# A change to a kernel

A Trainium2 kernel in raw Bass. Each change is traced through the code before it is run; then its result is given, and at the end why.

## The inputs

From the reference program:

~~~python
D_MODEL = 2048
BATCH = 1
SEQ = 256
DEPTH = 2
W_CONV = D_MODEL // 2
HEAD_DIM = 64
N_Q_HEADS = (D_MODEL // 2) // HEAD_DIM
N_KV_HEADS = N_Q_HEADS // 4
GQA_GROUP = N_Q_HEADS // N_KV_HEADS
W_ATT = N_Q_HEADS * HEAD_DIM
W_KV = N_KV_HEADS * HEAD_DIM
W_MIX = W_CONV + W_ATT
IN_SPLITS = [W_CONV, W_CONV, W_CONV, W_ATT, W_KV, W_KV, W_ATT]
W_IN = sum(IN_SPLITS)
CONV_WIDTH = 31
CONV_PAD = CONV_WIDTH // 2
WINDOW = 128
BLK = 128
NUM_BUCKETS = 32
MAX_DISTANCE = 128
PLE_DIM = 256
EPS = 1e-6
NEG = -1e30
N_MIXERS = 2
BLOCK = 128
NEG_INF = -1e30
RMS_EPS = 1e-6
FOX_HEAD_DIM = 64
FOX_HEADS = D_MODEL // FOX_HEAD_DIM
FOX_WIDTH = FOX_HEADS * FOX_HEAD_DIM
FOX_IN = 4 * FOX_WIDTH + FOX_HEADS
SWA_HEAD_DIM = 64
SWA_Q_HEADS = D_MODEL // SWA_HEAD_DIM
SWA_KV_HEADS = SWA_Q_HEADS // 8
SWA_GROUP = SWA_Q_HEADS // SWA_KV_HEADS
SWA_WINDOW = 128
SWA_WIDTH = SWA_Q_HEADS * SWA_HEAD_DIM
SWA_KV_WIDTH = SWA_KV_HEADS * SWA_HEAD_DIM
ROPE_THETA = 500000.0
def setup_inputs(seed=0):
    out = dict(first_inputs(seed))
    for name, value in second_inputs(seed + 1).items():
        if name != "x":
            out[name + "_2"] = value
    return out
def setup_inputs(seed=0):
    import zlib
    import numpy as np
    out = dict(_drawn_inputs(seed))
    spreads = {}
    factors = {'norm_g': 5.873,
     'conv_b': 4.519,
     'cln_g': 7.49,
     'cln_b': 8.0,
     'sink': 8.0,
     'pe_g': 4.456,
     'norm_g_2': 6.484,
     'swa_sinks_2': 35.066,
     'final_g_2': 7.501}
    for name, (base, spread) in spreads.items():
        noise = np.random.default_rng([zlib.crc32(name.encode()), seed]).standard_normal(out[name].shape)
        drawn = base * np.exp(spread * noise) if base else spread * noise
        out[name] = __import__('jax').numpy.asarray(drawn.astype(out[name].dtype))
    for name, factor in factors.items():
        out[name] = (out[name] * factor).astype(out[name].dtype)
    return out
~~~

## The kernel

This version passes the check below. Parts that the changes do not touch are left out, as marked.

~~~python
from contextlib import ExitStack, contextmanager
import numpy as np
import concourse.bass as bass
from concourse import mybir
F32 = mybir.dt.float32
F32R = mybir.dt.float32r
ALU = mybir.AluOpType
ACT = mybir.ActivationFunctionType
AX = mybir.AxisListType
P = 128
S = 256
D = 2048
KT = D // P
NB = S // P
CH = 512
CT = CH // P
RING = 4
PK = 2
PIECES = KT // PK
AHEAD = 3
HD = 64
GH = CH // HD
QSCALE = float(HD) ** -0.5
EPS = 1e-6
NEG = -1e30
WC = 1024
CC = WC // P
TAPS = 31
PAD = TAPS // 2
SP_ = S + 2 * PAD
NDVE = CC
GAINS = 5
CONSTS = 9
REL = 512
# ... lines 35 to 37 left out
C_VAL, C_GLU, C_Z, C_Q, C_KV, C_GATE = 0, 2, 4, 6, 8, 9
PER = {
    "fox": dict(
        act_step=8, att_done=8, bias_in=48, dve_step=16, gate_act=1, gemm_done=32, gemm_free=4,
# ... lines 42 to 45 left out
        act_step=9, att_done=8, dve_step=19, gate_act=1, gemm_done=16, gemm_free=2, keys_in=48,
# ... lines 47 to 58 left out
    def inc(self, name, by=1):
        self.n[name] = self.n.get(name, 0) + by
        self.latest = name
        return self.sems[name], by
    def dma(self, name):
        self.n[name] = self.n.get(name, 0) + 16
        return self.sems[name], 16
    def again(self, name, back=0):
# ... lines 67 to 73 left out
    def see(self, name, by=1):
        self.skip(name, by)
        return self.again(name)
    def own(self):
        return self.again(self.latest)
    def skip(self, name, by=1):
        self.n[name] = self.n.get(name, 0) + by
    @contextmanager
    def loop(self, eng, name, turns):
        before = dict(self.n)
# ... lines 84 to 93 left out
def spread(ap, at, n):
    dims = [list(d) for d in ap.ap]
    dims.insert(1 + at, [0, n])
    return bass.AP(tensor=ap.tensor, offset=ap.offset, ap=dims)
def row_to_partitions(ap, n):
    return bass.AP(tensor=ap.tensor, offset=ap.offset, ap=[[0, n]] + [list(d) for d in ap.ap])
def two_blocks(nc, x, p, norm_g, w_in, conv_w, conv_b, cln_g, cln_b, sink, rel_bias, w_out, w_pe, pe_g,
               w_pg, final_g, norm_g_2, fox_w_in_2, fox_b_f_2, fox_w_out_2, swa_w_in_2, swa_sinks_2,
               swa_w_out_2, final_g_2, ident_c, tri_c, onehot_c, band_c, masks_c, rope_c, rot_c, out):
    depth = w_in.shape[0]
    per_layer = 11 + 4 + 4 + 4
    with ExitStack() as ctx:
        def sb(name, shape, dt=F32):
# ... lines 107 to 119 left out
        kk = sb("kk", [2, 2 * S])
        v = sb("v", [NB, CH])
        gate = sb("gate", [CT, S])
        pt = sb("pt", [2, 4 * P])
        turned = sb("turned", [CT, S])
        glu = sb("glu", [CC, SP_])
        cacc = sb("cacc", [CC, S])
# ... lines 127 to 132 left out
        rs = sb("rs", [S + NB])
        rs2 = sb("rs2", [S + NB])
        diag = sb("diag", [NB, P])
        diag2 = sb("diag2", [NB, P])
        mean = sb("mean", [S])
        gains = sb("gains", [8, KT])
        both_gains = sb("both_gains", [KT])
        cw = sb("cw", [CC, depth, TAPS])
        cvec = sb("cvec", [3, depth, CC])
# ... lines 142 to 151 left out
        masks = cacc[:, 3, :]
        bf = cacc[0:FH, 2, P:P + 1]
# ... lines 154 to 162 stand in the diff
        G = [bank("g0", 2), bank("g1", 2)]
        SB = bank("scores")
        TB = bank("weights_t")
        OB = bank("att_out")
        MB = bank("misc")
# ... lines 168 to 170 left out
        ck_d = nc.dram_tensor("ck_scratch", [FH, S], F32, kind="Internal").ap()
# ... lines 172 to 185 left out
        sems["gemm_done"] = sems["w_used"]
# ... lines 187 to 191 left out
        win = w_in.rearrange("l (k p) n -> p l k n", p=P)
        wout = w_out.rearrange("l (k p) n -> p l k n", p=P)
        wpe = w_pe.rearrange("l (k p) n -> p l k n", p=P)
# ... lines 195 to 202 stand in the diff
        def _(sp):
            t = Tally(sems, PER)
            piece = [0]
            def load(src):
                slot = piece[0] % RING
                piece[0] += 1
                t.skip("w_split")
# ... lines 210 to 216 stand in the diff
                        before[n]()
                    load(w(PK * i, PK * i + PK, col))
# ... lines 219 to 222 left out
                def go():
                    cols = slice(g * CH, (g + 1) * CH)
                    sp.dma_start(u[:, :].rearrange("p (b d) -> p b d", b=NB)[:, :, cols],
                                 x[0].rearrange("(b p) d -> p b d", p=P)[:, :, cols]).then_inc(*t.dma(f"x_in{g}"))
                return go
            for l in range(depth):
# ... lines 229 to 232 left out
                def bias0():
                    sp.wait_ge(*t.again("rel_out"))
                    sp.sem_inc(sems["waited"], 1)
                    sp.wait_ge(*t.again("maxed"))
                    sp.sem_inc(sems["waited"], 1)
                    bias(0)
                def bias1():
                    sp.wait_ge(*t.see("maxed"))
# ... lines 241 to 246 stand in the diff
                        before = {g: x_part(g) for g in range(4)}
                    if n == 4:
# ... lines 249 to 260 stand in the diff
                return lambda a, b, c: fin[:, a:b, bass.ds(g * CH + part * D, CH)] if not isinstance(g, int) \
                    else fin[:, a:b, g * CH + part * D:g * CH + part * D + CH]
            def fox_attention(g):
                def fox_bias():
                    sp.wait_ge(*t.again("ck_out"))
# ... lines 266 to 324 left out
        def _(pe):
# ... lines 326 to 497 left out
            for l in range(depth):
# ... lines 499 to 510 left out
                def ln_sum(n):
                    def go():
# ... lines 513 to 519 stand in the diff
                            pe.wait_ge(*t.again("t_free"))
                            for b in range(NB):
# ... lines 522 to 534 stand in the diff
                def values1(g):
                    return lambda j, kb: v[:, kb, (2 * g + j // 4) * HD:(2 * g + j // 4 + 1) * HD]
                def keys_there():
# ... lines 538 to 564 stand in the diff
            A, B = XY if depth % 2 == 0 else XY[::-1]
            chunk("T", A, 0, ready=True, work={11: [stats(2)], 15: [spread_rs((diag, diag2))]})
            slot = piece[0] % RING
# ... lines 568 to 649 left out
        ue = u[:, :].rearrange("p (k s) -> p k s", k=KT)
# ... lines 651 to 653 left out
        def _(dve):
            t = Tally(sems, PER)
            def split():
                if not t.loops and t.n["w_split"] >= RING + TOTAL:
                    return
                slot = t.n["w_split"] % RING
                dve.wait_ge(*t.see("w_rounded"))
                dve.tensor_tensor(w_lo[:, slot, :], stage[:, slot, :], w_hi[:, slot, :].bitcast(F32), ALU.subtract).then_inc(*t.inc("w_split"))
            def chunk(hooks=None, pieces=PIECES):
                for i in range(pieces):
# ... lines 664 to 672 stand in the diff
            def scaled(dst, k=1.0):
                def how(g):
                    dve.wait_ge(*t.own())
                    dve.scalar_tensor_tensor(out=dst, in0=g, scalar=k, in1=spread(rs[:, 0:S], 0, CT),
                                                op0=ALU.mult, op1=ALU.mult).then_inc(*t.inc("gemm_free"))
                return how
            def keys_values():
                def how(g):
                    dve.wait_ge(*t.own())
                    dve.tensor_tensor(kk[:, 0, :].rearrange("p (j s) -> p j s", j=2), g[:, 0:2, :],
                                         spread(rs[:, 0:S], 0, 2), ALU.mult).then_inc(*t.inc("dve_step"))
                    for b in range(NB):
                        dve.tensor_scalar(v[:, b, 0:S], g[:, 2 + b, :], rs[:, S + b:S + b + 1], None, ALU.mult).then_inc(*t.inc("gemm_free" if b else "dve_step"))
                return how
            def var():
                def go():
                    dve.wait_ge(*t.see("stat_done"))
                    dve.wait_ge(*t.own())
                    dve.tensor_scalar(rs[:, S:], MB[:, 0:NB], 1.0 / D, EPS, ALU.mult, ALU.add).then_inc(*t.inc("var_ready"))
                return go
# ... lines 693 to 702 left out
                    dve.tensor_tensor(s_[:, 0:2, :], s_[:, 0:2, :], s_[:, 2:4, :], ALU.add).then_inc(*t.inc("dve_step"))
# ... lines 704 to 707 left out
                        dve.tensor_tensor(s_[:, 0, :], s_[:, 0, :], s_[:, 1, :], ALU.add).then_inc(*t.inc("dve_step"))
# ... lines 709 to 742 left out
                    dve.tensor_tensor(top[:, :, :], mx[:, :, :], s8, ALU.max).then_inc(*t.inc("dve_step"))
                    dve.wait_ge(*t.own())
                    dve.tensor_scalar(nbias[:, :, :], top[:, :, :], -1.0, None, ALU.mult).then_inc(*t.inc("dve_step"))
# ... lines 746 to 754 left out
                        dve.tensor_tensor(d, d, es[:, 4 * lot:4 * lot + 4, :], ALU.add).then_inc(*t.inc("dve_step"))
# ... lines 756 to 772 left out
            def low_of(src, dst_hi, dst_lo):
                def go():
                    dve.wait_ge(*t.see("y_rounded"))
                    dve.tensor_tensor(dst_lo, src, dst_hi.bitcast(F32), ALU.subtract).then_inc(*t.inc("operand_ready"))
                return go
# ... lines 778 to 790 left out
                dve.tensor_copy(cvec[:, :, :, :], MB[:, 0:3 * depth * CC].rearrange("p (a l c) -> p a l c", a=3, l=depth)).then_inc(*t.inc("dve_step"))
# ... lines 792 to 794 left out
                dve.tensor_tensor(relt, SB[0:16, :], band, ALU.add).then_inc(*t.inc("rel_bias_done"))
                dve.tensor_tensor(both_gains[:, :], gains[:, 4, :], gains[:, 5, :], ALU.mult).then_inc(*t.inc("dve_step"))
                t.skip("glu_zeroed")
            def gain_of(n):
                return lambda k: both_gains[:, k:k + 1] if n == 4 else gains[:, n, k:k + 1]
            XY = ((a_hi, a_lo), (b_hi, b_lo))
# ... lines 801 to 805 left out
            low(XY[0], 0, gain_of(0))()
            split()
# ... lines 808 to 869 stand in the diff
                    def bias_there():
                        dve.wait_ge(*t.see("bias_in", 16))
                    hooks = {k: [] for k in (2, 3, 5, 6)}
                    for j in range(GH):
# ... lines 874 to 928 stand in the diff
                    def go():
                        dve.wait_ge(*t.own())
                        for k in range(4 * g, 4 * g + 4):
# ... lines 932 to 942 stand in the diff
                        dve.wait_ge(*t.see("gemm_free"))
                        dve.wait_ge(*t.own())
                        dve.tensor_tensor(gate[:, :, :], gate[:, :, :], ue[:, 4 * g:4 * g + 4, :], ALU.mult).then_inc(*t.inc("dve_step"))
                        dve.wait_ge(*t.own())
# ... lines 947 to 953 stand in the diff
                for g in range(3):
                    chunk({1: [add_e(g)], 3: [add_squares(g, i, sums) for i in range(sums)], 5: [low((b_hi_, b_lo_), g, next_gain)]})
                tail = {0: [add_e(3)], 2: [low((b_hi_, b_lo_), 3, next_gain)], 3: [add_squares(3, i, sums) for i in range(sums)]}
            A, B = XY if depth % 2 == 0 else XY[::-1]
            def gained(g):
                def go():
                    for k in range(4 * g, 4 * g + 4):
                        dve.scalar_tensor_tensor(out=h[:, k, :], in0=h[:, k, :], scalar=gains[:, 4, k:k + 1], in1=rs2[:, 0:S],
                                                 op0=ALU.mult, op1=ALU.mult).then_inc(*t.inc("dve_step"))
# ... lines 963 to 966 left out
                dve.tensor_scalar(rs2[:, S:], MB[:, 0:NB], 1.0 / D, EPS, ALU.mult, ALU.add).then_inc(*t.inc("dve_step"))
                dve.tensor_scalar(rs[:, S:], MB[:, NB:2 * NB], 1.0 / D, None, ALU.mult).then_inc(*t.inc("dve_step"))
# ... lines 969 to 971 left out
                dve.tensor_tensor(rs[:, S:], rs[:, S:], mx[:, 0, :], ALU.mult).then_inc(*t.inc("dve_step"))
# ... lines 973 to 978 left out
                dve.tensor_copy(rs2[:, 0:S], MB[:, S:2 * S]).then_inc(*t.inc("dve_step"))
# ... lines 980 to 987 left out
                dve.tensor_tensor(lf_rows, OB[0:FH, 0:S], rs[0:FH, 0:S], ALU.mult).then_inc(*t.inc("dve_step"))
                dve.wait_ge(*t.see("consts2_in", 16 * 5))
                dve.wait_ge(*t.own())
                dve.tensor_scalar(lf_rows, lf_rows, bf, None, ALU.add).then_inc(*t.inc("dve_step"))
# ... lines 992 to 994 left out
                dve.tensor_scalar(lf_rows, lf_rows, 0.0, None, ALU.min).then_inc(*t.inc("dve_step"))
# ... lines 996 to 1004 left out
                dve.tensor_copy(ck[:, :, 0, :], OB[:, 0:NB * FH].rearrange("p (b h) -> p b h", b=NB)).then_inc(*t.inc("dve_step"))
# ... lines 1006 to 1017 left out
                    dve.tensor_tensor(top[:, :, :], mx[:, :, :], cq, ALU.add).then_inc(*t.inc("dve_step"))
# ... lines 1019 to 1035 left out
                def how(acc):
                    dve.wait_ge(*t.own())
                    d = h[:, 4 * g:4 * g + 4, :]
                    dve.tensor_tensor(d, d, acc, ALU.add).then_inc(*t.inc("gemm_free"))
# ... lines 1040 to 1055 left out
                    dve.tensor_tensor(x_, x_, spread(rope[:, 0, :], 0, n), ALU.mult).then_inc(*t.inc("dve_step"))
# ... lines 1057 to 1080 left out
                def go():
                    for k in range(4 * g, 4 * g + 4):
                        dve.tensor_scalar(h[:, k, :], h[:, k, :], gains[:, 7, k:k + 1], None, ALU.mult).then_inc(*t.inc("h_new" if k % 4 == 3 else "dve_step"))
# ... lines 1084 to 1099 left out
        def _(act):
            t = Tally(sems, PER)
            def fetch(dst, src, name):
                act.dma_start(dst, src).then_inc(*t.dma(name))
            def rounded():
# ... lines 1105 to 1111 stand in the diff
            def chunk(hooks=None, pieces=PIECES):
                for i in range(pieces):
                    rounded()
                    for step in (hooks or {}).get(i, ()):
                        step()
            def f_(out, in_, func, name="act_step", **kw):
                return act.activation(out, in_, func, **kw).then_inc(*t.inc(name))
            def high(dst, g, gain):
                def go():
                    for k in range(4 * g, 4 * g + 4):
                        f_(dst[0][:, k, :], h[:, k, :], ACT.Copy, "x_rounded", scale=gain(k))
                return go
            def square(g, src, first=True):
                def go():
                    act.wait_ge(*t.again("ssq_done", 1))
                    f_((gate, turned)[g % 2][:, :, :], src[:, 4 * g:4 * g + 4, :], ACT.Square, "sq_done")
                    t.skip("ssq_done")
                return go
# ... lines 1130 to 1139 left out
            def gain_of(n):
                return lambda k: both_gains[:, k:k + 1] if n == 4 else gains[:, n, k:k + 1]
# ... lines 1142 to 1158 left out
                def go():
                    for j in heads_:
                        act.wait_ge(*t.see("pt_done"))
                        act.copy(pt[:, j % 2, 0:n], (TB, SB)[j % 2][:, 0:n]).then_inc(*t.inc("t_free"))
                return go
            def gate_silu(chunks):
                def go():
                    act.wait_ge(*t.see("gemm_free", chunks))
                    f_(gate[:, :, :], gate[:, :, :], ACT.Silu, "gate_act")
                return go
            def high_of(src, dst, event, n=1):
                def go():
                    act.wait_ge(*t.see(event, n))
                    act.copy(dst, src).then_inc(*t.inc("y_rounded"))
                return go
# ... lines 1174 to 1197 left out
            h_wait()
            high(XY[0], 1, gain_of(0))()
            rounded()
# ... lines 1201 to 1217 stand in the diff
                def swap_keys():
                    act.wait_ge(*t.see("gemm_free"))
                    for a, b in ((0, HD), (HD, 0)):
                        fetch(kk[a:a + HD, 1, :], kk[b:b + HD, 0, :], "keys_swapped")
# ... lines 1222 to 1238 stand in the diff
                        act.wait_ge(*t.again("gemm_free"))
# ... lines 1240 to 1249 stand in the diff
                       3: [copy_turned("full", (0, 1))], 4: [copy_turned("full", (2, 3))],
                       5: [copy_turned("full", (4, 5))], 6: [copy_turned("full", (6, 7))]})
                chunk({0: [gate_silu(3)], 1: [high_of(gate[:, :, :], B[0][:, 8:12, :], "mb_free")],
                       7: [exps("full", (0, 1))]})
# ... lines 1254 to 1266 stand in the diff
                def gate_sig(c):
                    src = g4((p1, p0)[c % 2])
                    def go():
                        act.wait_ge(*t.see("gemm_done", PIECES))
# ... lines 1271 to 1274 left out
                    return go
# ... lines 1276 to 1283 stand in the diff
                tail = {0: [gate_sig(3)], 1: [h_wait, high(B, 3, next_gain)], 2: [squares(3)]}
            A, B = XY if depth % 2 == 0 else XY[::-1]
# ... lines 1286 to 1353 left out
        def _(pool):
# ... lines 1355 to 1361 left out
            def inverse_root(x_, diagonal, event, name):
                pool.wait_ge(*t.see(event))
# ... lines 1364 to 1374 stand in the diff
            for x_ in (rs2[:, S:], rs[:, S:]):
                pool.tensor_tensor(x_, x_, spread(minus_half[:, 0], 0, NB), ALU.pow).then_inc(*t.inc("pool_step"))
            pool.wait_ge(*t.own())
            pool.tensor_tensor(rs[:, S:], rs[:, S:], rs2[:, S:], ALU.mult).then_inc(*t.inc("pool_step"))
# ... lines 1379 to 1405 left out
    onehot = ((np.arange(buckets)[:, None] == bucket[None, :]) & inside[None, :]).astype(f32)
    band = np.broadcast_to(np.where(inside, 0.0, NEG).astype(f32), (16, REL)).copy()
# ... lines 1408 to 1423 left out
def kernel(**inputs):
# ... lines 1425 to 1429 left out
    for name, a in given:
        arrays[f"in_{name}_dram"] = a
        args.append(nc.dram_tensor(f"in_{name}_dram", a.shape, mybir.dt.from_np(a.dtype), kind="ExternalInput").ap())
    args.append(nc.dram_tensor("out_0_dram", (1, S, D), F32, kind="ExternalOutput").ap())
# ... lines 1434 to 1436 left out
~~~

## The check

Each version is built for the chip and then run in the instruction-level simulator with its race detector on. The run must end, and the outputs must be finite and agree with the reference within bounds. A version can fail by a data race, a semaphore race, a deadlock, NaN or inf, wrong values, a read of memory that it has not written, or a refusal by the build. The simulator fills memory that was never written with NaN and refuses most reads of bytes that still belong to an earlier tile.

## Change 1, to the kernel above

~~~diff
--- before.py
+++ after.py
@@ -154,9 +154,9 @@
         lf_rows, lf_scratch = cacc[0:FH, 6, :], cacc[0:FH, 7, :]
         nck = cacc[0:FH, 5, :]
         tri = cacc[:, 4, :]
-        flat = glu[:, :, :].rearrange("p c s -> p (c s)")
-        onehot, relt, band = flat[0:32, 0:REL], flat[0:16, REL:2 * REL], flat[0:16, 2 * REL:3 * REL]
-        relb = flat[0:32, 3 * REL:3 * REL + 16]
+        onehot, relt, band = kk[0:32, 0, :], kk[0:16, 1, :], v[0:16, 0, :]
+        relb = v[0:32, 1, 0:16]
+        z = [b[:, :, :].rearrange("p a (j s) -> p (a j) s", s=S) for b in (v, kk)]
         vec_rows = cacc[:, 0, 0:P]
         cvec_rows = cacc[0:3 * depth * CC, 1, 0:P]
         conv_rows = cacc[0:depth * TAPS, 2:6, :].rearrange("p a b -> p (a b)")
@@ -195,8 +195,10 @@
         wpg = w_pg.rearrange("l (k p) n -> p l k n", p=P)
         fin, fout = rows(fox_w_in_2[0]), rows(fox_w_out_2[0])
         sin_, sout = rows(swa_w_in_2[0]), rows(swa_w_out_2[0])
-        ORDER = (C_VAL, C_GLU, C_VAL + 1, C_GLU + 1, C_KV, C_Q, C_Q + 1, C_GATE, C_GATE + 1, C_Z, C_Z + 1)
-        WOUT1 = (4, 5, 6, 7, 0, 1, 2, 3)
+        ORDER = (None, None, None, None, C_KV, C_Q, C_Q + 1, C_GATE, C_GATE + 1, C_Z, C_Z + 1)
+        ATT_HALF, CONV_HALF = (4, 5, 6, 7), (0, 1, 2, 3)
+        HP = PIECES // 2
+        LAYER_PIECES = 11 * PIECES + 4 + 8 * PIECES
         INORDER = tuple(range(PIECES))
         block = ctx.enter_context(nc.Block())
         @block.sync
@@ -210,7 +212,12 @@
                 sp.wait_ge(*t.again("w_split", RING))
                 sp.sem_inc(sems["waited"], 1)
                 dst = stage[:, slot, 0:int(np.prod(src.shape[1:]))]
-                sp.dma_start(dst.rearrange("p (k n) -> p k n", k=src.shape[1]), src).then_inc(*t.dma(f"w_loaded{slot}"))
+                dst = dst.rearrange("p (k n) -> p k n", k=src.shape[1])
+                if len(src.shape) == 4:
+                    for i in range(2):
+                        sp.dma_start(dst[:, :, i * S:(i + 1) * S], src[:, :, i, :]).then_inc(*t.dma(f"w_loaded{slot}"))
+                else:
+                    sp.dma_start(dst, src).then_inc(*t.dma(f"w_loaded{slot}"))
             def chunk(w, col, order=INORDER, before=None):
                 for n, i in enumerate(order):
                     if before and n in before:
@@ -241,6 +248,7 @@
                     sp.sem_inc(sems["waited"], 1)
                     bias(1)
                 wi = lambda a, b, c: win[:, l, a:b, c * CH:(c + 1) * CH]
+                vg = win[:, l, :, 0:2 * WC].rearrange("p k (h n c) -> p k h n c", h=2, c=S)
                 for n, c in enumerate(ORDER):
                     before = None
                     if l == 0 and n == 0:
@@ -249,12 +257,16 @@
                         before = {0: bias0}
                     if n == 7:
                         before = {4: bias1}
-                    chunk(wi, c, before=before)
+                    if n < 4:
+                        chunk(lambda a, b, n: vg[:, a:b, :, n, :], n, before=before)
+                    else:
+                        chunk(wi, c, before=before)
                 t.skip("maxed")
                 for c in range(4):
                     load(wpe[:, l, :, c * CH:(c + 1) * CH])
-                for c in range(4):
-                    chunk(lambda a, b, c: wout[:, l, a:b, c * CH:(c + 1) * CH], c, WOUT1)
+                for half_ in (ATT_HALF, CONV_HALF):
+                    for c in range(4):
+                        chunk(lambda a, b, c: wout[:, l, a:b, c * CH:(c + 1) * CH], c, half_)
                 for c in range(4):
                     chunk(lambda a, b, c: wpg[:, l, a:b, c * CH:(c + 1) * CH], c)
             def fox_part(part, g):
@@ -513,7 +525,8 @@
                         pe.wait_ge(*t.see("ln_sum"))
                         if n == 0:
                             pe.wait_ge(*t.again(misc_reader[0]))
-                            misc_reader[0] = "ln_used"
+                            misc_reader[0] = "ln_centred"
+                            t.skip("ln_centred", 2)
                             mm = pe.matmul(MB[:, 0:S], ones[:, :], mean[:, :], start=True, stop=True)
                         else:
                             pe.wait_ge(*t.again("s_free"))
@@ -522,13 +535,12 @@
                                 mm = pe.matmul(SB[:, S + b:S + b + 1], mean[:, b * P:(b + 1) * P], ones[:, 0:1],
                                                start=b == 0, stop=True, skip_group_check=True)
                         mm.then_inc(*t.inc("ln_bc"))
-                        t.skip("ln_used")
                     return go
                 def ln_spread():
                     pe.wait_ge(*t.see("ln_pow"))
                     pe.matmul(SB[:, 0:S], ones[:, :], diag2[:, :, :].rearrange("p b s -> p (b s)"), start=True,
                                     stop=True).then_inc(*t.inc("ln_spread"))
-                    t.skip("ln_scaled")
+                    t.skip("ln_scaled", 2)
                 keys = lambda j: kk[half(j):half(j) + HD, 0 if (j // 4) % 2 == j % 2 else 1, :]
                 def keys1(g):
                     return lambda j: keys(j)[:, g * S:(g + 1) * S]
@@ -538,27 +550,26 @@
                     taken()
                     pe.wait_ge(*t.see("keys_swapped", 32))
                 p0, p1 = flip, 1 - flip
-                chunk("T", A, p0, ready=True, work={0: [turn_x(2)], 3: [turn_x(3)], 11: [turn_consts]} if l == 0 else None)
-                chunk("T", A, p1, work={2: [stats()], 7: [spread_rs()]})
+                chunk("T", A, p0, ready=True, work={13: [stats()]} | ({0: [turn_x(2)], 3: [turn_x(3)], 11: [turn_consts]} if l == 0 else {}))
+                chunk("T", A, p1, work={1: [spread_rs()]})
                 chunk("T", A, p0)
                 chunk("T", A, p1, work={2: [turn_p]})
                 chunk("KV", A, p0)
                 chunk("T", A, p1)
-                if l == 0:
-                    pe.wait_ge(*t.again("rel_bias_done"))
                 chunk("T", A, p0, work=score_slots("full", keys1(0), 3, 3, keys_there))
                 chunk("T", A, p1, work=heads("full", values1(0), 6))
                 chunk("T", A, p0, work=score_slots("full", keys1(1), 3, 3, taken))
-                work = heads("full", values1(1), 6)
-                work[9] = [ln_sum(0)]
-                chunk("T", A, p1, work=work)
-                chunk("T", A, p0, work={9: [ln_sum(1)], 12: [ln_spread]})
+                chunk("T", A, p1, work=heads("full", values1(1), 6))
+                chunk("T", A, p0)
                 pe.wait_ge(*t.again("p_split"))
                 for c in range(4):
                     chunk("T", (pe_hi, pe_lo), (p1, p0)[c % 2], pieces=1)
                 for c in range(4):
-                    chunk("T", B, (p1, p0)[c % 2], ready=c == 0, order=WOUT1,
-                          work={4: [stats()], 9: [spread_rs()]} if c == 2 else None)
+                    chunk("T", B, (p1, p0)[c % 2], ready=c == 0, order=ATT_HALF, pieces=HP,
+                          work={2: {2: [ln_sum(0)]}, 3: {1: [ln_sum(1)], 5: [ln_spread]}}.get(c))
+                for c in range(4):
+                    chunk("T", B, (p1, p0)[c % 2], ready=c == 0, order=CONV_HALF, pieces=HP,
+                          work={1: [stats()], 6: [spread_rs()]} if c == 2 else None)
                 for c in range(4):
                     chunk("T", A, (p1, p0)[c % 2], ready=c == 0)
                 t.skip("h_new", 4)
@@ -664,9 +675,9 @@
                     split()
                     for step in (hooks or {}).get(i, ()):
                         step()
-            def evac(parity, how):
-                def go():
-                    dve.wait_ge(*t.see("gemm_done", PIECES))
+            def evac(parity, how, pieces=PIECES):
+                def go():
+                    dve.wait_ge(*t.see("gemm_done", pieces))
                     dve.wait_ge(*t.again("gemm_free"))
                     how(g4(parity))
                 return go
@@ -808,62 +819,74 @@
             split()
             low(XY[0], 1, gain_of(0))()
             split()
-            tail = {0: [x_new(2)], 1: [x_new(3), low(XY[0], 2, gain_of(0))], 2: [low(XY[0], 3, gain_of(0))],
-                    3: [add_squares(0)], 4: [add_squares(1)], 5: [add_squares(2)], 6: [add_squares(3)], 7: [consts]}
+            tail = {0: [x_new(2)], 1: [x_new(3), low(XY[0], 2, gain_of(0))], 2: [low(XY[0], 3, gain_of(0)), add_squares(0)],
+                    3: [add_squares(1)], 4: [add_squares(2)], 5: [add_squares(3)], 6: [consts]}
             for l in range(depth):
                 (a_hi_, a_lo_), (b_hi_, b_lo_) = (XY, XY[::-1])[l % 2]
                 p0, p1 = l % 2, 1 - l % 2
-                def glu_mul(s):
+                def val_glu(n):
+                    def how(g):
+                        dve.wait_ge(*t.own())
+                        for d, src, event in ((glu[:, 2 * n:2 * n + 2, PAD:PAD + S], g[:, 0:2, :], "dve_step"),
+                                              (gate[:, 2 * (n % 2):2 * (n % 2) + 2, :], g[:, 2:4, :], "gemm_free")):
+                            dve.scalar_tensor_tensor(out=d, in0=src, scalar=1.0, in1=spread(rs[:, 0:S], 0, 2),
+                                                     op0=ALU.mult, op1=ALU.mult).then_inc(*t.inc(event))
+                    return how
+                def glu_mul(n):
                     def go():
                         dve.wait_ge(*t.see("gate_act"))
                         dve.wait_ge(*t.own())
-                        d = glu[:, 4 * s:4 * s + 4, PAD:PAD + S]
-                        dve.tensor_tensor(d, d, gate[:, :, :], ALU.mult).then_inc(*t.inc("glu_done"))
+                        d = glu[:, 2 * n:2 * n + 2, PAD:PAD + S]
+                        dve.tensor_tensor(d, d, gate[:, 2 * (n % 2):2 * (n % 2) + 2, :], ALU.mult).then_inc(*t.inc("glu_done"))
                         dve.wait_ge(*t.own())
                     return go
-                TURNS = ((0, 1), (2, 3), (4, 5), (6, 7))
+                PAIRS = CC // 2
+                def ln_add(i):
+                    for n, c in enumerate((2 * i, 2 * i + 1)):
+                        if i == 0 and n == 0:
+                            continue
+                        dve.wait_ge(*t.own())
+                        dve.tensor_tensor(mean[:, :], cacc[:, 0, :] if i == 0 else mean[:, :], cacc[:, c, :], ALU.add).then_inc(
+                            *t.inc("ln_sum" if c == CC - 1 else "dve_step"))
+                    dve.wait_ge(*t.own())
                 def taps(first, n):
                     def go():
                         for m in range(first, first + n):
-                            at = 0
-                            for group in TURNS:
-                                if m < at + len(group) * TAPS:
-                                    k, c = divmod(m - at, len(group))
-                                    c = group[c]
-                                    src = glu[:, c, k:k + S]
-                                    if k:
-                                        dve.wait_ge(*t.again("dve_step", len(group) - 1))
-                                    if k == 0:
-                                        dve.tensor_scalar(cacc[:, c, :], src, cw[:, c, l, 0:1], cvec[:, 0, l, c:c + 1],
-                                                             ALU.mult, ALU.add).then_inc(*t.inc("dve_step"))
-                                    else:
-                                        dve.scalar_tensor_tensor(out=cacc[:, c, :], in0=src, scalar=cw[:, c, l, k:k + 1],
-                                                                    in1=cacc[:, c, :], op0=ALU.mult, op1=ALU.add).then_inc(*t.inc("dve_step"))
-                                    break
-                                at += len(group) * TAPS
+                            i, m = divmod(m, 2 * TAPS)
+                            k, c = divmod(m, 2)
+                            c += 2 * i
+                            src = glu[:, c, k:k + S]
+                            if k == 0:
+                                dve.tensor_scalar(cacc[:, c, :], src, cw[:, c, l, 0:1], cvec[:, 0, l, c:c + 1],
+                                                  ALU.mult, ALU.add).then_inc(*t.inc("dve_step"))
+                            else:
+                                dve.wait_ge(*t.again("dve_step", 1))
+                                dve.scalar_tensor_tensor(out=cacc[:, c, :], in0=src, scalar=cw[:, c, l, k:k + 1],
+                                                         in1=cacc[:, c, :], op0=ALU.mult, op1=ALU.add).then_inc(*t.inc("dve_step"))
+                            if m == 2 * TAPS - 1:
+                                ln_add(i)
                     return go
                 spent = [0]
-                def some(n):
-                    n = min(n, NDVE * TAPS - spent[0])
-                    f = taps(spent[0], n)
-                    spent[0] += n
-                    return f
-                def conv_chunk(hooks, per_piece, start=0):
+                def conv_chunk(hooks, counts, pieces=PIECES):
                     hooks = {k: list(s) for k, s in hooks.items()}
-                    for i in range(start, PIECES):
-                        hooks.setdefault(i, []).append(some(per_piece))
-                    chunk(hooks)
+                    for i, n in enumerate(counts):
+                        n = min(n, CC * TAPS - spent[0])
+                        hooks.setdefault(i, []).append(taps(spent[0], n))
+                        spent[0] += n
+                    chunk(hooks, pieces)
                 def p_low():
                     dve.wait_ge(*t.see("p_rounded"))
                     dve.tensor_tensor(pe_lo[:, :, :], MB[:, :].rearrange("p (k s) -> p k s", k=2),
                                          pe_hi[:, :, :].bitcast(F32), ALU.subtract).then_inc(*t.inc("p_split"))
+                tail.setdefault(7, []).append(var())
                 chunk(tail)
-                chunk({0: [lambda: dve.wait_ge(*t.again("glu_zeroed"))], 2: [var()],
-                       4: [take_rs, evac(p0, scaled(glu[:, 0:4, PAD:PAD + S]))]})
-                conv_chunk({0: [evac(p1, scaled(gate[:, :, :]))], 2: [glu_mul(0)]}, 5, 3)
-                conv_chunk({0: [evac(p0, scaled(glu[:, 4:8, PAD:PAD + S]))], 4: [p_low]}, 5)
-                conv_chunk({0: [evac(p1, scaled(gate[:, :, :]))], 2: [glu_mul(1)]}, 5)
-                conv_chunk({0: [evac(p0, keys_values())]}, 5)
+                conv_chunk({1: [lambda: dve.wait_ge(*t.again("glu_zeroed")), take_rs, evac(p0, val_glu(0))], 3: [glu_mul(0)]},
+                           (0, 0, 0, 4, 4, 4, 4, 4))
+                STEADY = (2, 4, 3, 4, 4, 4, 4, 4)
+                conv_chunk({0: [evac(p1, val_glu(1))], 2: [glu_mul(1)]}, STEADY)
+                conv_chunk({0: [evac(p0, val_glu(2))], 2: [glu_mul(2)], 4: [p_low]}, STEADY)
+                conv_chunk({0: [evac(p1, val_glu(3))], 2: [glu_mul(3)]}, STEADY)
+                conv_chunk({0: [evac(p0, keys_values())]}, STEADY)
                 def q_in(parity):
                     return evac(parity, scaled(q[:, :, :], QSCALE))
                 def attention(g):
@@ -874,55 +897,58 @@
                         hooks[(2, 3, 5, 6)[j // 2]].append(biased("full", j, bias_there))
                     hooks[7] = [with_sink(sinks[:, l * 16 + g * GH:l * 16 + (g + 1) * GH])]
                     return hooks
-                conv_chunk({0: [q_in(p1)]} | attention(0), 4)
-                conv_chunk({0: [q_in(p0)], 1: [norms("full", 0)], 2: [norms("full", 1)]}, 5)
+                conv_chunk({0: [q_in(p1)]} | attention(0), (2, 3, 1, 1, 0, 0, 1, 3))
+                conv_chunk({0: [q_in(p0)], 1: [norms("full", 0)], 2: [norms("full", 1)]}, (2, 0, 0, 2, 3, 3, 3, 3))
                 conv_chunk({0: [evac(p1, scaled(gate[:, :, :]))], 1: [gated]} | attention(1)
-                           | {2: [low_of(gate[:, :, :], b_hi_[:, 8:12, :], b_lo_[:, 8:12, :]), biased("full", 0, lambda: dve.wait_ge(*t.see("bias_in", 16))), biased("full", 1)]}, 4)
-                assert spent[0] == NDVE * TAPS
-                def conv_out(s):
-                    def go():
-                        dve.wait_ge(*t.see("az_act"))
-                        if s == 0:
-                            dve.wait_ge(*t.see("conv_act"))
+                           | {2: [low_of(gate[:, :, :], b_hi_[:, 8:12, :], b_lo_[:, 8:12, :]), biased("full", 0, lambda: dve.wait_ge(*t.see("bias_in", 16))), biased("full", 1)]},
+                           (0, 0, 0, 0, 1, 0, 1, 3))
+                conv_chunk({0: [evac(p0, scaled(gate[:, :, :]))], 1: [norms("full", 0)], 2: [norms("full", 1)]},
+                           (2, 0, 0, 2, 3, 3, 3, 3))
+                conv_chunk({0: [gated, low_of(gate[:, :, :], b_hi_[:, 12:16, :], b_lo_[:, 12:16, :]), evac(p1, scaled(z[0]))]},
+                           (1, 2, 3, 3, 3, 3, 3, 3))
+                conv_chunk({0: [evac(p0, scaled(z[1]))]}, (2, 3, 3, 3), 4)
+                t.skip("gemm_done", 4)
+                t.skip("gemm_free", 4)
+                def centre(s):
+                    if s == 0:
+                        dve.wait_ge(*t.see("ln_bc"))
+                    dve.wait_ge(*t.own())
+                    d = cacc[:, 4 * s:4 * s + 4, :]
+                    dve.scalar_tensor_tensor(out=d, in0=spread(MB[:, 0:S], 0, 4), scalar=-1.0 / WC, in1=d,
+                                             op0=ALU.mult, op1=ALU.add).then_inc(*t.inc("ln_centred"))
+                def ln_total():
+                    dve.wait_ge(*t.see("ln_sq", 2))
+                    sq = glu[:, :, PAD:PAD + S]
+                    for n in (4, 2):
+                        dve.tensor_tensor(sq[:, 0:n, :], sq[:, 0:n, :], sq[:, n:2 * n, :], ALU.add).then_inc(*t.inc("dve_step"))
                         dve.wait_ge(*t.own())
-                        d = cacc[:, 4 * s:4 * s + 4, :]
-                        dve.tensor_tensor(d, d, glu[:, 4 * s:4 * s + 4, PAD:PAD + S], ALU.mult).then_inc(*t.inc("conv_gated"))
-                        low_of(d, b_hi_[:, 4 * s:4 * s + 4, :], b_lo_[:, 4 * s:4 * s + 4, :])()
-                    return go
-                def ln_total(src, first=False):
-                    def go():
-                        if not first:
-                            dve.wait_ge(*t.see("ln_sq"))
-                        dve.wait_ge(*t.own())
-                        dve.tensor_reduce(mean[:, :], src.rearrange("p j s -> p s j"), AX.X, ALU.add).then_inc(*t.inc("ln_sum"))
-                    return go
-                def centre():
-                    dve.wait_ge(*t.see("ln_bc"))
-                    dve.tensor_scalar(rs2[:, 0:S], MB[:, 0:S], 1.0 / WC, None, ALU.mult).then_inc(*t.inc("ln_used"))
-                    dve.wait_ge(*t.own())
-                    dve.tensor_tensor(cacc[:, :, :], cacc[:, :, :], spread(rs2[:, 0:S], 0, CC), ALU.subtract).then_inc(*t.inc("ln_centred"))
+                    dve.tensor_tensor(mean[:, :], sq[:, 0, :], sq[:, 1, :], ALU.add).then_inc(*t.inc("ln_sum"))
                 def ln_var():
                     dve.wait_ge(*t.see("ln_bc"))
                     dve.wait_ge(*t.own())
                     dve.tensor_scalar(rs2[:, S:], SB[:, S:S + NB], 1.0 / WC, EPS, ALU.mult, ALU.add).then_inc(*t.inc("ln_used"))
-                def ln_scale():
-                    dve.wait_ge(*t.see("ln_spread"))
-                    dve.wait_ge(*t.own())
-                    dve.tensor_tensor(cacc[:, :, :], cacc[:, :, :], spread(SB[:, 0:S], 0, CC), ALU.mult).then_inc(*t.inc("ln_scaled"))
-                squares = u[:, 0:CC * S].rearrange("p (j s) -> p j s", j=CC)
-                chunk({0: [evac(p0, scaled(gate[:, :, :]))], 1: [norms("full", 0)], 2: [norms("full", 1)],
-                       3: [ln_total(cacc[:, :, :], True)], 5: [centre]})
-                chunk({0: [gated, evac(p1, scaled(glu[:, 0:4, PAD:PAD + S])), low_of(gate[:, :, :], b_hi_[:, 12:16, :], b_lo_[:, 12:16, :])],
-                       1: [ln_total(squares)], 2: [ln_var], 4: [ln_scale]})
-                chunk({0: [evac(p0, scaled(glu[:, 4:8, PAD:PAD + S]))]}, 4)
-                t.skip("gemm_done", 4)
-                t.skip("gemm_free", 4)
+                def ln_scale(s):
+                    if s == 0:
+                        dve.wait_ge(*t.see("ln_spread"))
+                    dve.wait_ge(*t.own())
+                    d = cacc[:, 4 * s:4 * s + 4, :]
+                    dve.tensor_tensor(d, d, spread(SB[:, 0:S], 0, 4), ALU.mult).then_inc(*t.inc("ln_scaled"))
+                def conv_gate(s):
+                    dve.wait_ge(*t.see("az_act"))
+                    dve.wait_ge(*t.see("conv_act"))
+                    dve.wait_ge(*t.own())
+                    d = cacc[:, 4 * s:4 * s + 4, :]
+                    dve.tensor_tensor(d, d, z[s], ALU.mult).then_inc(*t.inc("conv_gated"))
+                def conv_low(s):
+                    low_of(cacc[:, 4 * s:4 * s + 4, :], b_hi_[:, 4 * s:4 * s + 4, :], b_lo_[:, 4 * s:4 * s + 4, :])()
+                def halves(f):
+                    return [lambda: f(0), lambda: f(1)]
                 def add_h(parity, g):
                     def how(acc):
                         dve.wait_ge(*t.own())
                         d = h[:, 4 * g:4 * g + 4, :]
                         dve.tensor_tensor(d, d, acc, ALU.add).then_inc(*t.inc("gemm_free"))
-                    return evac(parity, how)
+                    return evac(parity, how, HP)
                 def h_low(g):
                     return low_of(h[:, 4 * g:4 * g + 4, :], a_hi_[:, 4 * g:4 * g + 4, :], a_lo_[:, 4 * g:4 * g + 4, :])
                 def e_gain(g):
@@ -932,11 +958,15 @@
                             dve.scalar_tensor_tensor(out=ue[:, k, :], in0=ue[:, k, :], scalar=gains[:, 2 + l, k:k + 1],
                                                         in1=rs[:, 0:S], op0=ALU.mult, op1=ALU.mult).then_inc(*t.inc("dve_step"))
                     return go
-                chunk({0: [conv_out(0)], 1: [conv_out(1)], 2: [add_squares(0)], 4: [add_squares(1)],
-                       5: [add_squares(2)], 7: [add_squares(3)]})
-                chunk({0: [add_h(p1, 0)], 2: [h_low(0)]})
-                chunk({0: [add_h(p0, 1)], 2: [h_low(1)], 3: [var()], 5: [take_rs, e_gain(0)], 6: [e_gain(1)]})
-                chunk({0: [add_h(p1, 2)], 2: [h_low(2)], 4: [e_gain(2)], 6: [e_gain(3)]})
+                conv_chunk({}, (4, 4, 4, 4), HP)
+                conv_chunk({0: [add_h(p1, 0)]}, (4, 4, 4, 4), HP)
+                assert spent[0] == CC * TAPS
+                chunk({0: [add_h(p0, 1)], 1: halves(centre), 3: [ln_total]}, HP)
+                chunk({0: [add_h(p1, 2), ln_var], 2: halves(ln_scale), 3: halves(conv_gate) + halves(conv_low)}, HP)
+                chunk({0: [add_h(p0, 3)], 1: [add_squares(0)], 2: [add_squares(1)]}, HP)
+                chunk({0: [add_h(p1, 0)], 1: [h_low(0)], 2: [add_squares(2)], 3: [add_squares(3)]}, HP)
+                chunk({0: [add_h(p0, 1)], 1: [h_low(1)], 2: [var()]}, HP)
+                chunk({0: [take_rs, add_h(p1, 2)], 1: [h_low(2)], 2: [e_gain(0)], 3: [e_gain(1)]}, HP)
                 def add_e(g):
                     def go():
                         t.skip("gemm_done", PIECES)
@@ -947,7 +977,7 @@
                         d = h[:, 4 * g:4 * g + 4, :]
                         dve.tensor_tensor(d, d, gate[:, :, :], ALU.add).then_inc(*t.inc("h_new"))
                     return go
-                chunk({0: [add_h(p0, 3)], 1: [h_low(3)]})
+                chunk({0: [add_h(p0, 3)], 1: [h_low(3)], 3: [e_gain(2)], 4: [e_gain(3)]})
                 last = l == depth - 1
                 sums = 2 if last else 1
                 next_gain = gain_of(4 if last else l + 1)
@@ -1105,7 +1135,9 @@
                 if not t.loops and t.n.get("w_rounded", 0) >= TOTAL:
                     return
                 slot = t.n.get("w_rounded", 0) % RING
-                act.wait_ge(*t.see(f"w_loaded{slot}", 16))
+                n = t.n.get("w_rounded", 0)
+                parts = 2 if n < depth * LAYER_PIECES and n % LAYER_PIECES < 4 * PIECES else 1
+                act.wait_ge(*t.see(f"w_loaded{slot}", 16 * parts))
                 t.skip("w_used")
                 act.wait_ge(*t.again("w_used", RING))
                 act.copy(w_hi[:, slot, :], stage[:, slot, :]).then_inc(*t.inc("w_rounded"))
@@ -1201,17 +1233,20 @@
             def rel_table():
                 act.wait_ge(*t.see("rel_bias_done"))
                 fetch(rel_d, relt, "rel_out")
-            tail = {0: [h_wait, high(XY[0], 2, gain_of(0))], 1: [h_wait, high(XY[0], 3, gain_of(0))], 2: [square(0, h)],
-                    3: [square(1, h)], 4: [square(2, h)], 5: [square(3, h)], 7: [rel_table]}
+            tail = {0: [h_wait, high(XY[0], 2, gain_of(0))], 1: [h_wait, high(XY[0], 3, gain_of(0)), square(0, h)],
+                    2: [square(1, h)], 3: [square(2, h)], 4: [square(3, h)], 6: [rel_table]}
             for l in range(depth):
                 B = XY[1 - l % 2]
                 A = XY[l % 2]
                 p0, p1 = l % 2, 1 - l % 2
                 act.wait_ge(*t.again("att_done"))
                 fetch(pt[:, :, 0:S], p[l, 0].rearrange("(b s) d -> s b d", s=P), "p_in")
-                def glu_sig():
-                    act.wait_ge(*t.see("gemm_free", 2))
-                    f_(gate[:, :, :], gate[:, :, :], ACT.Sigmoid, "gate_act")
+                def glu_sig(n):
+                    def go():
+                        act.wait_ge(*t.see("gemm_free"))
+                        d = gate[:, 2 * (n % 2):2 * (n % 2) + 2, :]
+                        f_(d, d, ACT.Sigmoid, "gate_act")
+                    return go
                 def p_high():
                     act.wait_ge(*t.see("p_turned"))
                     act.copy(pe_hi[:, :, :], MB[:, :].rearrange("p (k s) -> p k s", k=2)).then_inc(*t.inc("p_rounded"))
@@ -1222,17 +1257,20 @@
                 def az_silu(s):
                     def go():
                         act.wait_ge(*t.see("gemm_free"))
-                        d = glu[:, 4 * s:4 * s + 4, PAD:PAD + S]
-                        f_(d, d, ACT.Silu, "az_act")
+                        f_(z[s], z[s], ACT.Silu, "az_act")
                     return go
-                def ln_squares():
-                    act.wait_ge(*t.see("ln_centred"))
-                    f_(u[:, 0:CC * S].rearrange("p (j s) -> p j s", j=CC), cacc[:, :, :], ACT.Square, "ln_sq")
-                def conv_silu():
-                    act.wait_ge(*t.see("ln_scaled"))
-                    for c in range(CC):
-                        f_(cacc[:, c, :], cacc[:, c, :], ACT.Silu, "conv_act" if c == CC - 1 else "act_step",
-                           scale=cvec[:, 1, l, c:c + 1], bias=cvec[:, 2, l, c:c + 1])
+                def ln_squares(s):
+                    def go():
+                        act.wait_ge(*t.see("ln_centred"))
+                        f_(glu[:, 4 * s:4 * s + 4, PAD:PAD + S], cacc[:, 4 * s:4 * s + 4, :], ACT.Square, "ln_sq")
+                    return go
+                def conv_silu(s):
+                    def go():
+                        act.wait_ge(*t.see("ln_scaled"))
+                        for c in range(4 * s, 4 * s + 4):
+                            f_(cacc[:, c, :], cacc[:, c, :], ACT.Silu, "conv_act" if c % 4 == 3 else "act_step",
+                               scale=cvec[:, 1, l, c:c + 1], bias=cvec[:, 2, l, c:c + 1])
+                    return go
                 def take_e(c):
                     def go():
                         act.wait_ge(*t.see("gemm_done"))
@@ -1240,10 +1278,10 @@
                         act.copy(ue[:, 4 * c:4 * c + 4, :], g4((p1, p0)[c % 2])).then_inc(*t.inc("gemm_free"))
                     return go
                 chunk(tail)
-                chunk()
-                chunk({1: [glu_sig]})
-                chunk({3: [p_high]})
-                chunk({1: [glu_sig]})
+                chunk({1: [glu_sig(0)]})
+                chunk({0: [glu_sig(1)]})
+                chunk({0: [glu_sig(2)], 3: [p_high]})
+                chunk({0: [glu_sig(3)]})
                 chunk({0: [swap_keys]})
                 chunk({7: [exps("full", (0, 1))]})
                 chunk({0: [exps("full", (2, 3, 4, 5))], 1: [exps("full", (6, 7))],
@@ -1254,13 +1292,16 @@
                 chunk({0: [exps("full", (2, 3, 4, 5))], 1: [exps("full", (6, 7))],
                        3: [copy_turned("full", (0, 1))], 4: [copy_turned("full", (2, 3))],
                        5: [copy_turned("full", (4, 5))], 6: [copy_turned("full", (6, 7)), gate_silu(1)]})
-                chunk({0: [high_of(gate[:, :, :], B[0][:, 12:16, :], "mb_free"), az_silu(0), ln_squares], 5: [conv_silu]})
+                chunk({0: [high_of(gate[:, :, :], B[0][:, 12:16, :], "mb_free"), az_silu(0)]})
                 t.skip("gemm_done", 11 * PIECES)
-                chunk({0: [az_silu(1)],
-                       1: [lambda: act.wait_ge(*t.see("ln_sum", 2)), take_e(0)], 2: [take_e(1)], 3: [take_e(2)]}, 4)
-                chunk({0: [take_e(3), high_of(cacc[:, 0:4, :], B[0][:, 0:4, :], "conv_gated")],
-                       1: [high_of(cacc[:, 4:8, :], B[0][:, 4:8, :], "conv_gated"), square(0, ue)],
-                       3: [square(1, ue)], 4: [square(2, ue)], 6: [square(3, ue)]})
+                chunk({0: [az_silu(1)], 1: [take_e(0)], 2: [take_e(1)], 3: [take_e(2)]}, 4)
+                chunk({0: [take_e(3)]}, HP)
+                chunk(pieces=HP)
+                chunk({1: [ln_squares(0), ln_squares(1)]}, HP)
+                chunk({2: [conv_silu(0), conv_silu(1)],
+                       3: [high_of(cacc[:, 0:4, :], B[0][:, 0:4, :], "conv_gated"),
+                           high_of(cacc[:, 4:8, :], B[0][:, 4:8, :], "conv_gated")]}, HP)
+                t.skip("gemm_free", 4)
                 t.skip("gemm_done", 4 * PIECES)
                 def h_high(g):
                     return high_of(h[:, 4 * g:4 * g + 4, :], A[0][:, 4 * g:4 * g + 4, :], "gemm_free")
@@ -1276,8 +1317,10 @@
                 last = l == depth - 1
                 squares = two_squares if last else lambda g: square(g, h)
                 next_gain = gain_of(4 if last else l + 1)
-                for g in range(3):
-                    chunk({1: [h_high(g)]})
+                chunk({0: [square(0, ue)], 1: [square(1, ue)]}, HP)
+                chunk({1: [h_high(0)], 2: [square(2, ue)], 3: [square(3, ue)]}, HP)
+                chunk({1: [h_high(1)]}, HP)
+                chunk({1: [h_high(2)]}, HP)
                 chunk({0: [h_high(3)]})
                 for g in range(3):
                     chunk({0: [gate_sig(g)], 2: [h_wait, squares(g)], 4: [high(B, g, next_gain)]})
@@ -1364,11 +1407,9 @@
                 pool.tensor_tensor(x_, x_, spread(minus_half[:, 0], 0, NB), ALU.pow).then_inc(*t.inc("pool_step"))
                 pool.wait_ge(*t.own())
                 pool.tensor_tensor(diagonal, spread(ident[:, :], 0, NB), spread(x_, 1, P), ALU.mult).then_inc(*t.inc(name))
-            pool.wait_ge(*t.see("rel_out", 16))
             pool.memset(glu[:, :, :], 0.0).then_inc(*t.inc("glu_zeroed"))
             for _ in range(depth):
                 inverse_root(rs[:, S:], diag[:, :, :], "var_ready", "rs_ready")
-                t.skip("ln_used")
                 inverse_root(rs2[:, S:], diag2[:, :, :], "ln_used", "ln_pow")
                 inverse_root(rs[:, S:], diag[:, :, :], "var_ready", "rs_ready")
             pool.wait_ge(*t.see("var_ready"))
~~~

### Trace

1. Hunks in order.
- Tables: `onehot`, `relt`, `band`, `relb` move from `glu` to `kk` and `v`; `z` views `v` and `kk` as [P,4,256].
- SP: the first four chunks become value/glu pairs loaded by two DMAs per piece on `w_loaded{slot}`; `wout` splits into `ATT_HALF` and `CONV_HALF`.
- PE: `misc_reader` becomes `ln_centred`; `ln_scaled` is skipped by 2; `ln_used` is no longer skipped; `stats`, `spread_rs`, `ln_sum`, `ln_spread` move; the `rel_bias_done` wait goes.
- DVE: `val_glu`, new `taps`, running `ln_add` into `mean`, layer norm in halves, eight `add_h`.
- ACT: doubled load wait, `glu_sig(n)`, `ln_squares` into `glu`, new hook places.
- Pool: the `rel_out` wait and one `ln_used` skip go.

2. Tables. `kk` and `v` hold 2 x 512 per partition. `onehot` and `relt` fill 512 (= `REL`) columns of `kk` rows 0 and 1; `band` fills `v` row 0, `relb` 16 columns of row 1. All start at partition 0. Can `keys_values` or `swap_keys` overwrite `relt` while the `rel_out` DMA reads it, now that Pool no longer waits? SP at n == 4 runs `sp.wait_ge(*t.again("rel_out"))` in `bias0` before loading the first KV piece. The KV `gemm_done` therefore follows the DMA, and `keys_values` follows that. The same chain (`rel_bias_done`, `rel_table`, `rel_out`, KV load) orders the DVE read of `SB` before the scores, so the removed PE wait is covered. Pool's memset of `glu` meets no table bytes, and DVE still waits `glu_zeroed` before `val_glu(0)`.

3. Loads. `vg` splits columns 0:2048 as h=2, n=4, c=256. For n=3 a piece is [P,2,2,256]: value columns 768:1024 and glu columns 1792:2048. The product is 1024, which matches two rows of 512. Each DMA has three dimensions. The Trainium skill warns that two DMAs sharing a semaphore can fill an intermediate count (DMA page); ACT waits for 32 more, the full sum of both, so no partial landing satisfies it. `LAYER_PIECES` = 88+4+64 = 156. Layer 0 doubles n = 0..31, layer 1 doubles 156..187, and n >= 312 takes one part. This matches SP: all other sources have three dimensions.

4. Taps. Counts: 20, then 4 x 29 = 116 (136), 11 (147), 16 (163), 5 (168), 16 (184), 21 (205), 11 (216), 16, 16 = 248 = 8 x 31. The assert holds. Pair 0 starts at chunk 1 hook 3 after `glu_mul(0)`. Pair 1 begins at tap 62, in chunk 3, after `glu_mul(1)` in chunk 2; pair 2 at tap 124 in chunk 5; pair 3 at tap 186 in chunk 10. Tap (k,c) needs (k-1,c), two taps back; `t.again("dve_step", 1)` leaves only the newest outstanding. `ln_add(0)` forms cacc0+cacc1 behind `t.own()`; each later channel waits again. `ln_sum` is raised at c == 7 only.

5. Gate halves. `val_glu(n)` writes `gate` half n%2 and raises `gemm_free` once; `glu_sig(n)` sees one; `glu_mul(n)` sees `gate_act`. Four pairs give four, KV one, q and gates four, z two: 11 in all. DVE evacuations count 11 x 8 `gemm_done`, then skip 4 for the `wpe` chunks, then take eight times 4 = 32, the former `wout` total. ACT takes four `take_e` increments (15), skips 4 for the attention half, and `h_high(0)` waits for 20, which is `add_h(p1, 0)` of the conv half. Both engines raise `gemm_free`, but `take_e` follows `az_silu(1)`'s wait, and `evac` waits `again("gemm_free")` at 15, so the increments cannot trade places.

6. `z`. Does `scaled(z[0])` hit `v` while PE reads attention values? It follows `gated` of the second half in the same hook, which consumes the attention output. The `att_done` wait itself is in left-out lines. The `gated` result passes through `mb_free` and `y_rounded` before the evacuation, so `gated` has finished by then. `kk` was last read by the scores before that. In layer 1, `keys_values` rewrites both on DVE after `conv_gate` read them there.

7. Layer norm, with A0..A3 the attention-half chunks and C0..C3 the conv half. Weights run about three pieces ahead, and rounding piece n needs PE past piece n-4.
- A2, k=2: `ln_sum(0)` needs the last taps of DVE A1 hook 3. DVE A2 hook 1 needs PE only past A2 piece 0, so `centre` receives `ln_bc` without a cycle.
- ACT A2 hook 1 sees `ln_centred` once per half, two increments. `ln_squares` overwrites `glu` after all taps, and only in `PAD:PAD + S`, leaving the zero pads.
- DVE A2 hook 3 sees `ln_sq` twice, folds 8 to 4 to 2 with waits, and writes `mean` after `ln_bc` showed that PE had read it.
- A3, k=1: `ln_sum(1)`; DVE hook 0 `ln_var`; Pool sees one `ln_used`; k=5 `ln_spread`. DVE hook 2 needs PE past A3 piece 1 (k=3), so it reaches `ln_scale`.
- ACT hook 2 sees `ln_scaled` twice and raises `conv_act` twice; hook 3 rounds both halves while DVE `conv_low` sees `y_rounded`.
No cycle appears. `centre` reads one PSUM input (`MB`) beside SBUF `d`, as the Trainium skill's PSUM page permits; -sum/1024 plus d is the centred value.

8. `MB` and `SB` reuse. `stats` at C2 waits `again(misc_reader[0])`, which is `ln_centred` with both counts skipped, so both `centre` reads are past. `ln_spread` writes `SB` only after `ln_pow`, hence after `ln_var` read it.

9. Moved statistics. In chunk 0, `square(3)` is ACT hook 4, `add_squares(3)` DVE hook 5, `consts` hook 6, `stats` k=13 in piece 6, `var` hook 7. DVE hook 6 needs PE past piece 5, whose k=11 holds `turn_consts`; hook 7 needs piece 6. `spread_rs` at chunk 1 k=1 meets `take_rs` at hook 1, which needs piece 0 only. Does `stats` now overwrite `MB` before `consts` copies `cvec`? The wait inside `stats` is left out. In the passing placement, `stats` in chunk 1 piece 1 needed only a split that preceded `consts` in DVE order, so the weights gave no protection there either; whatever wait gave it is not printed, and this point stays unproven.

10. Second statistics. `square(0)` and `square(1)` run in C0, 2 and 3 in C1; `add_squares(3)` in C1 hook 3; `stats` C2 k=1; `var` C2 hook 2 needs PE past C2 piece 1; `spread_rs` k=6; `take_rs` C3. `e_gain(2)` and `(3)` run in the first `wpg` chunk, before `add_e(0)` in the next. `gate` is free for `gate_sig`, since ACT waits there for `ssq_done`, which `add_squares` raises after reading it. `take_e` may write `ue` earlier because `ln_squares` no longer uses `u`.

11. Half chunks on PE. The body of `chunk` is left out, so its use of `order` and `pieces` cannot be confirmed. The `operand_ready` increments come as attention 2, then conv 2, matching the two `ready=c == 0` chunks. The two `add_h` passes sum the halves into `h`, so the product is unchanged.

12. Weighing. All printed counts agree and each moved buffer has a closing wait. The riskiest new access is `z`/`kk` over the tables and keys, closed by `bias0` ahead of the KV load and by `gated` ahead of the z evacuation. The remaining doubt lies in the hidden `stats` wait and the hidden PE `chunk`. The forecast is that the version passes.

Verdict before the run: it passes the check (chance of passing: 77 in 100).

### Result

The version passed the check. It also gave the right result on a Trainium2 chip.

## Why change 1 passed

A near version deadlocked:

~~~text
DeadlockException: Deadlock detected!
simulate(): machine quiescent with 60 timeline(s) still parked — deadlock:
  core 0 I-16017: parked on SemWait { wait: SyncWait { sync_type: semaphore, id: 153, ant_name: Some("ln_spread"), wait_mode: sem_ge_imm, wait_value: Some(1), wait_reg: None }, receive_overhead_ns: 11 }
  core 0 I-19129: parked on SemWait { wait: SyncWait { sync_type: semaphore, id: 144, ant_name: Some("ln_scaled"), wait_mode: sem_ge_imm, wait_value: Some(2), wait_reg: None }, receive_overhead_ns: 8 }
[cut]
~~~

From that version to this one:

~~~diff
--- before.py
+++ after.py
@@ -1411,5 +1411,4 @@
             for _ in range(depth):
                 inverse_root(rs[:, S:], diag[:, :, :], "var_ready", "rs_ready")
-                t.skip("ln_used")
                 inverse_root(rs2[:, S:], diag2[:, :, :], "ln_used", "ln_pow")
                 inverse_root(rs[:, S:], diag[:, :, :], "var_ready", "rs_ready")
~~~

The place where it could most easily have broken is the `ln_used` handshake. Formerly `centre` and `ln_var` each raised `ln_used`, so Pool skipped one count per layer and waited for the second.

The change makes `centre` raise `ln_centred`, once per half. Only `ln_var` still does `.then_inc(*t.inc("ln_used"))`, once per layer. Dropping `t.skip("ln_used")` from Pool's loop makes its waits 1 and 2 over the two layers, which match the increments.

The near version differs only by keeping that skip. In layer 0 Pool would wait for 2 while `ln_var` gives 1. `ln_pow` is then never raised, PE's `ln_spread` stops at `pe.wait_ge(*t.see("ln_pow"))`, and DVE stops before `ln_scale`. The message shows both effects: a wait for `ln_spread` at 1, and one for `ln_scaled` at 2, since `ln_scale` never runs. It names neither the engines nor Pool's own wait, which likely falls in the cut part. The rule comes from the code: the count that a waiter waits for must not exceed the increments that the producers really issue.

PE's tally changed too: its `ln_used` skip goes, and `misc_reader` becomes `ln_centred`, skipped by 2 for the two halves.

The trace in hindsight. Step 7 decided the case: "Pool sees one `ln_used`" is the count that the near version gets wrong, and its chain `ln_var`, `ln_pow`, `ln_spread`, `ln_scale` is the one the message shows broken. The tap sum of 248 and the 156 pieces per layer recount correctly. Steps 6, 8, 9 and 11 rested partly on left-out lines: the `att_done` wait, the wait inside `stats` (which step 8 stated as a fact and step 9 called left out), and PE's `chunk`. The simulator pass settles those doubts for the checked run. The chip run shows the right result there, without proving an order on every schedule. Step 12 named the `z` and table reuse as riskiest, while the near version broke at the semaphore count.

To carry over. When a change moves an increment to another semaphore or splits it into halves, recount each waiter's skips on the old and new semaphores per layer, on every engine that keeps its own tally.
